# A change to a kernel

A Trainium2 kernel in Tile. Each change is traced through the code before it is run; then its result is given, and at the end why.

## The inputs

From the reference program:

~~~python
D_MODEL = 1024
BATCH = 1
SEQ = 1024
DEPTH = 2
EPS = 1e-6
MEM_LEN = 256
N_BRANCH = 4
A_WIDTH = 256
A_GROUPS = 4
A_GROUP_DIM = A_WIDTH // A_GROUPS
A_CHUNK = 128
B_HEADS = 8
B_NOPE = 64
B_ROPE = 32
B_QK_DIM = B_NOPE + B_ROPE
B_VDIM = 64
B_Q_RANK = 768
B_KV_RANK = 256
B_WIDTH = B_HEADS * B_VDIM
ATTN_BLOCK = 128
ROPE_THETA = 10000.0
C_WIDTH = 256
C_GROUP = 16
C_GROUPS = C_WIDTH // C_GROUP
C_STATE = 64
M_HEADS = 4
M_HEAD_DIM = 64
M_WIDTH = M_HEADS * M_HEAD_DIM
IN_SIZES = (A_WIDTH, A_WIDTH, A_WIDTH,
            B_Q_RANK, B_KV_RANK, B_ROPE, B_WIDTH,
            C_WIDTH, C_WIDTH,
            M_WIDTH, M_WIDTH,
            N_BRANCH * D_MODEL)
IN_WIDTH = sum(IN_SIZES)
kernel_name = "hybrid_gated_gmlp_mla_s5_memxattn"
~~~

The reference program's inputs, by name, type and shape:

~~~text
x: float32 [1, 1024, 1024]
mem: float32 [1, 256, 1024]
positions: int32 [1, 1024]
norm_g: float32 [2, 1024]
w_in: float32 [2, 1024, 7456]
b_merge: float32 [2, 4096]
a_norm_g: float32 [2, 256]
a_w_s: float32 [2, 4, 128, 128]
a_b_s: float32 [2, 4, 128]
b_q_norm_g: float32 [2, 768]
b_kv_norm_g: float32 [2, 256]
b_w_uq: float32 [2, 768, 768]
b_w_ukv: float32 [2, 256, 1024]
b_qk_g_q: float32 [2, 96]
b_qk_g_k: float32 [2, 96]
c_a_re: float32 [2, 16, 64]
c_a_im: float32 [2, 16, 64]
c_log_dt: float32 [2, 16]
c_b_re: float32 [2, 16, 64, 16]
c_b_im: float32 [2, 16, 64, 16]
c_c_re: float32 [2, 16, 16, 64]
c_c_im: float32 [2, 16, 16, 64]
c_d: float32 [2, 256]
c_w_glu: float32 [2, 256, 256]
c_b_glu: float32 [2, 256]
m_norm_g: float32 [2, 1024]
m_w_kv: float32 [2, 1024, 512]
m_qk_g_q: float32 [2, 64]
m_qk_g_k: float32 [2, 64]
w_br_a: float32 [2, 256, 1024]
w_br_b: float32 [2, 512, 1024]
w_br_c: float32 [2, 256, 1024]
w_br_m: float32 [2, 256, 1024]
w_out: float32 [2, 1024, 1024]
~~~

## The kernel

This version passes the check below. Parts that the changes do not touch are left out, as marked.

~~~python
import math
from contextlib import ExitStack
import concourse.bass as bass
import concourse.tile as tile
from concourse import mybir
from concourse.masks import make_identity
F32 = mybir.dt.float32
F32R = mybir.dt.float32r
BF16 = mybir.dt.bfloat16
I32 = mybir.dt.int32
AF = mybir.ActivationFunctionType
ALU = mybir.AluOpType
AX = mybir.AxisListType
MUL, ADD, SUB = ALU.mult, ALU.add, ALU.subtract
P = 128
D = 1024
S = 1024
EPS = 1e-6
NEG = -1.0e30
TWO_PI = 2.0 * math.pi
C1 = 6.28125
C2 = 1.9350051879882812e-3
C3 = TWO_PI - C1 - C2
MAGIC = 12582912.0
GELU_C = math.sqrt(2.0 / math.pi)
GELU_A = 0.044715
QK_SCALE = 96.0 ** -0.5
M_SCALE = 64.0 ** -0.5
B_CKV, B_CQ, B_CIN, B_BG, B_MG, B_CG, B_AU, B_AG, B_MQ, B_MRG = 0, 2, 8, 10, 14, 16, 18, 20, 22, 24
BR_KT = (2, 4, 2, 2)
BR_OFF = (0, 2, 6, 8)
CONSTS = (("norm_g", 8), ("b_merge", 32), ("gq_norm", 6), ("gkv_norm", 2), ("b_glu", 2), ("gm_norm", 8), ("gmq", 1), ("gmk", 1),
          ("b_s", 4), ("c_d", 16), ("c_a_re", 8), ("c_a_im", 8), ("c_log_dt", 8), ("gq_nope", 1), ("gk_nope", 1),
          ("gq_x1", 1), ("gq_x2", 1), ("gk_rope", 32))
class Trunk:
    def __init__(self, ctx, tc, a, out, depth):
        self.tc, self.nc, self.a, self.out, self.L = tc, tc.nc, a, out, depth
        mk = lambda **k: ctx.enter_context(tc.tile_pool(**k))
# ... lines 39 to 48 left out
        self.nid = 0
    def _n(self, base):
        self.nid += 1
        return f"{base}_{self.nid}"
    def U(self, base="u", dt=F32):
        n = self._n(base)
        return self.up.tile([P, 1024], dt, tag="u", name=n)
    def C(self, shape, base, dt=F32):
        n = self._n(base)
        return self.cp.tile(shape, dt, tag=n, name=n)
    def ss(self, n, base="s"):
        assert n <= 64
        t = self.sp.tile([P, 64], F32, tag="ss", name=self._n(base))
        return t[:, :n]
    def mm(self):
        return self.pmm.tile([P, 1024], F32, tag="mm", name=self._n("mm"))
    def tr(self):
        return self.ptr.tile([P, 512], F32, tag="tr", name=self._n("tr"))
    def pv(self):
        return self.ppv.tile([P, 512], F32, tag="pv", name=self._n("pv")) if self.ppv else self.tr()
    def psum(self, ctx, first):
        mk = lambda n, b: ctx.enter_context(self.tc.tile_pool(name=n, bufs=b, space=bass.MemoryType.PSUM))
        self.pbg = mk("pbg", 2 if first else 1)
        self.ppv = None if first else mk("ppv", 1)
    def tt(self, out, x, y, op, eng=None):
        (eng or self.nc.vector).tensor_tensor(out=out, in0=x, in1=y, op=op)
    def ts(self, out, x, s1, op0, s2=None, op1=None, eng=None):
        kw = {} if op1 is None else {"op1": op1}
        (eng or self.nc.vector).tensor_scalar(out=out, in0=x, scalar1=s1, scalar2=s2, op0=op0, **kw)
    def stt(self, out, x, s, y, op0, op1):
        self.nc.vector.scalar_tensor_tensor(out=out, in0=x, scalar=s, in1=y, op0=op0, op1=op1)
    def act(self, out, x, f, **k):
        self.nc.scalar.activation(out, x, f, **k)
    def split(self, hi, lo, src, gain=None, sub_eng=None):
        if gain is None:
            self.act(hi, src, AF.Copy)
            self.tt(lo, src, hi.bitcast(F32), SUB, eng=sub_eng)
        elif isinstance(gain, float):
            self.act(hi, src, AF.Copy, scale=gain)
            self.stt(lo, src, gain, hi.bitcast(F32), MUL, SUB)
        else:
            self.act(hi, src, AF.Identity, scale=gain)
            self.stt(lo, src, gain, hi.bitcast(F32), MUL, SUB)
    def rsqrt(self, x, n):
        y, h, t = self.ss(n, "ry"), self.ss(n, "rh"), self.ss(n, "rt")
        self.ts(y.bitcast(I32), x.bitcast(I32), 1, ALU.arith_shift_right)
        self.ts(y.bitcast(I32), y.bitcast(I32), -1, MUL, 0x5F3759DF, ADD)
        self.ts(h, x, -0.5, MUL)
        for _ in range(3):
            self.tt(t, y, y, MUL)
            self.tt(t, t, h, MUL)
            self.stt(y, t, 1.5, y, ADD, MUL)
        return y
    def sincos(self, sin, cos, x, n, tmp):
        k, r, b = tmp
        self.ts(k, x, 1.0 / TWO_PI, MUL, MAGIC, ADD)
        self.ts(k, k, MAGIC, SUB)
        self.stt(r, k, -C1, x, MUL, ADD)
        self.stt(r, k, -C2, r, MUL, ADD)
        self.stt(r, k, -C3, r, MUL, ADD)
        self.ts(r, r, math.pi, ALU.min, -math.pi, ALU.max)
        self.act(sin, r, AF.Sin)
        self.stt(b, r, -1.0, r, MUL, ALU.max)
        self.act(cos, b, AF.Sin, scale=-1.0, bias=self.half_pi)
    def wsplit(self, ap, n, gains=None, keep=False, bg=False, raw=None, eng=None):
        raw = (self.wraw(bg) if raw is None else raw)[:, :n]
        self.nc.sync.dma_start(out=raw, in_=ap)
        hi, lo = (self.U("wkh", F32R), self.U("wkl", F32R)) if keep else self.wpair(bg)
        if gains is None:
            self.nc.vector.tensor_copy(hi[:, :n], raw)
            self.tt(lo[:, :n], raw, hi[:, :n].bitcast(F32), SUB, eng=eng or self.nc.gpsimd)
        else:
            m = n // len(gains)
            for k, g in enumerate(gains):
                sl = slice(k * m, (k + 1) * m)
                self.split(hi[:, sl], lo[:, sl], raw[:, sl], gain=g)
        return hi, lo
    def spread(self, out, rows):
        for k in range(2):
            self.nc.sync.dma_start(out=out[k * 64:k * 64 + 64], in_=rows[k:k + 1].to_broadcast([64, S]))
    def wraw(self, bg=False):
        if bg:
            return self.bp.tile([P, 1024], F32, tag="br", bufs=1, name=self._n("br"))
        return self.wp.tile([P, 1024], F32, tag="wr", name=self._n("wr"))
    def wpair(self, bg=False):
        pool, x = (self.bp, "b") if bg else (self.wp, "w")
        return [pool.tile([P, 1024], F32R, tag=x + t, name=self._n(x + t)) for t in "hl"]
    def mmr(self, out, lhsT, rhs, start, stop):
        self.nc.tensor.matmul(out, lhsT, rhs, start=start, stop=stop)
    def block(self, w, xs, nkt):
        ps = self.mm()
        self.block_into(ps, w, 0, xs, nkt)
        return ps
    def block_into(self, ps, w, woff, xs, nkt, kts=None):
        hi, lo = w
        for kt in kts or range(nkt):
            sl = slice(woff + kt * P, woff + (kt + 1) * P)
            xh, xl = xs[kt]
            for j, (wa, xa) in enumerate(((hi, xh), (hi, xl), (lo, xh))):
                for h in range(2):
                    self.mmr(ps[:, h * 512:(h + 1) * 512], wa[:, sl], xa[:, h * 512:(h + 1) * 512],
                             kt == 0 and j == 0, kt == nkt - 1 and j == 2)
    def half_block(self, ps, w, xs, hs):
        hi, lo = w
        for kt in range(8):
            sl = slice(kt * P, (kt + 1) * P)
            xh, xl = xs[kt]
            self.mmr(ps, hi[:, sl], xh[:, hs], kt == 0, False)
            self.mmr(ps, hi[:, sl], xl[:, hs], False, False)
            self.mmr(ps, lo[:, sl], xh[:, hs], False, kt == 7)
    def cm(self, l, bi, xs):
        return self.block(self.wsplit(self.a["w_cm"][l, bi], 1024), xs, 8)
    def load_consts(self):
        a, L = self.a, self.L
        n = a["consts"].shape[1]
        pk = self.C([P, n], "consts")
        self.nc.sync.dma_start(out=pk, in_=a["consts"])
        at = 0
        for name, w in CONSTS:
            setattr(self, name, pk[:, at:at + w * L])
            at += w * L
        self.invf = pk[:, at:at + 16]
        self.invf_col = pk[:, at + 16:at + 17]
    def setup(self):
        nc, a, L = self.nc, self.a, self.L
        C = self.C
        self.ident = C([P, P], "ident")
        make_identity(nc, self.ident)
        self.identb = C([P, P], "identb", BF16)
        make_identity(nc, self.identb)
        self.ones = C([P, 1], "ones")
        nc.vector.memset(self.ones, 1.0)
        self.onesr = C([P, P], "onesr", F32R)
        nc.vector.tensor_copy(self.onesr, self.ones.to_broadcast([P, P]))
        self.zerob = C([P, P], "zerob", BF16)
        nc.gpsimd.memset(self.zerob, 0.0)
        self.maskb = C([P, P], "maskb", BF16)
        nc.gpsimd.memset(self.maskb, 0.0)
        nc.gpsimd.affine_select(out=self.maskb, in_=self.maskb, pattern=[[-1, P]], compare_op=ALU.is_ge,
                                fill=NEG, base=0, channel_multiplier=1)
        self.half_pi = C([P, 1], "hpi")
        nc.gpsimd.memset(self.half_pi, math.pi / 2)
        cols = self.U("cols")
        nc.gpsimd.memset(cols[:, 0:36], 0.0)
        self.sel2 = C([P, 2], "sel2")
        for sel, n, w in ((cols[:, 6:8], 2, 64),):
            nc.gpsimd.memset(sel, 1.0)
            nc.gpsimd.affine_select(out=sel, in_=sel, pattern=[[-w, n]], compare_op=ALU.is_ge, fill=0.0,
                                    base=0, channel_multiplier=1)
            nc.gpsimd.affine_select(out=sel, in_=sel, pattern=[[w, n]], compare_op=ALU.is_ge, fill=0.0,
                                    base=w - 1, channel_multiplier=-1)
        nc.vector.reduce_sum(out=cols[:, 16:24], in_=self.ident.rearrange("p (f h) -> p h f", f=16), axis=AX.X)
        nc.gpsimd.memset(cols[:, 34:35], 1.0)
        nc.vector.tensor_copy(self.sel2, cols[:, 6:8])
        self.selr = C([P, 36], "selr", F32R)
        nc.vector.tensor_copy(self.selr, cols[:, 0:36])
        self.cscr = self.dp.tile([256, 8, P], F32, name="cscr")
        self.yscr = self.dp.tile([256, 8, P], F32, name="yscr")
        self.gscr = self.dp.tile([2, P, S], F32, name="gscr")
        self.qscr = self.dp.tile([2, P, S], F32, name="qscr")
        self.xscr = self.dp.tile([8, P, S], F32, name="xscr")
        self.kscr = self.dp.tile([96, 8, S], F32, name="kscr")
        self.vscr = self.dp.tile([8, P, 8, 64], F32, name="vscr")
        self.q2scr = self.dp.tile([96, 8, S], F32, name="q2scr")
        self.rkscr = self.dp.tile([64, P], F32, name="rkscr")
        self.tabscr = self.dp.tile([2, P, S], F32, name="tabscr")
        self.ybscr = self.dp.tile([4, P, S], F32, name="ybscr")
        self.bgscr = self.dp.tile([len(BG), P, S], F32, name="bgscr")
        self.ysscr = self.dp.tile([8, P, S], F32, name="ysscr")
        self.riscr = self.dp.tile([6, 16, P], F32, name="riscr")
        self.ymscr = self.dp.tile([2, P, S], F32, name="ymscr")
    def setup_tables(self):
        nc, a, L = self.nc, self.a, self.L
        C = self.C
# ... lines 223 to 227 left out
        self.shscr = self.dp.tile([P, S], F32, name="shscr")
# ... lines 229 to 301 left out
    def make_xg(self, l, c, xt):
        hi, lo = self.U(f"xh{c}", F32R), self.U(f"xl{c}", F32R)
        self.split(hi, lo, xt, gain=self.norm_g[:, l * 8 + c:l * 8 + c + 1])
        if c == 0:
            self.xacc = self.wraw(True)
            self.xg = []
            if l == 0:
                self.tt(self.xacc, xt, xt, MUL, eng=self.nc.gpsimd)
            else:
                self.act(self.xacc, xt, AF.Square)
        else:
            sq = self.U("xsq")
            self.act(sq, xt, AF.Square)
            self.tt(self.xacc, self.xacc, sq, ADD, eng=self.nc.gpsimd)
        self.xg.append((hi, lo))
    def tok_sums(self, acc, nt=8):
        ps = self.pv()
        for t in range(nt):
            self.nc.tensor.matmul(ps[:, t:t + 1], acc[:, t * P:(t + 1) * P], self.ones, start=True, stop=True)
        return ps[:, :nt]
    def inv_rms(self, sums, n, width, pre=None):
        m = self.ss(n, "ms")
        if pre is None:
            self.ts(m, sums, 1.0 / width, MUL, EPS, ADD)
            return self.rsqrt(m, n)
        q = self.ss(n, "q")
        self.tt(q, pre, pre, MUL)
        self.tt(m, sums, q, MUL)
        self.ts(m, m, 1.0 / width, MUL, EPS, ADD)
        r = self.rsqrt(m, n)
        self.tt(r, r, pre, MUL)
        return r
    def keep(self, src, n, base):
        t = self.lp.tile([P, n], F32, tag=base, name=self._n(base))
        self.nc.vector.tensor_copy(t, src)
        return t
    def x_stats(self):
        self.rs = self.keep(self.inv_rms(self.tok_sums(self.xacc), 8, D), 8, "rs")
    def x_rows(self):
        hi, lo = self.U("dgh", F32R), self.U("dgl", F32R)
        v = lambda x: x.rearrange("p (t j) -> p t j", t=8)
        wide = lambda x: x.unsqueeze(2).to_broadcast([P, 8, P])
        ident = self.ident.unsqueeze(1).to_broadcast([P, 8, P])
        rh = self.ss(8, "rsh").bitcast(F32R)
        rl = self.ss(8, "rsl")
        nc = self.nc
        nc.vector.tensor_copy(rh, self.rs)
        self.tt(rl, self.rs, rh.bitcast(F32), SUB)
        self.tt(v(hi), ident, wide(rh.bitcast(F32)), MUL)
        self.tt(v(lo), ident, wide(rl), MUL)
        ps = self.mm()
        for h in range(2):
            hs = slice(h * 512, (h + 1) * 512)
            self.mmr(ps[:, hs], self.onesr, hi[:, hs], True, False)
            self.mmr(ps[:, hs], self.onesr, lo[:, hs], False, True)
        self.rsb = self.U("rsb")
        self.act(self.rsb, ps, AF.Copy)
    def s5_small(self, l):
        nc, a = self.nc, self.a
# ... lines 361 to 386 left out
    def s5_tables(self, l, q):
# ... lines 388 to 409 left out
        cst = hv(self.U("cst"))
# ... lines 411 to 417 left out
        ps = self.pv()
# ... lines 419 to 422 left out
        G = gs[:, q * 128:(q + 1) * 128]
        self.act(G, ps[:, 0:128], AF.Copy)
        mst, shift = self.U("mst"), self.U("shift")
# ... lines 426 to 433 left out
        ph = hv(self.U("ph"))
# ... lines 435 to 463 left out
    def s5_input(self, l):
        w = self.wcin if l == 0 else [self.wsplit(self.a["w_cm"][l, B_CIN + b], 1024) for b in range(2)]
        ps = [self.mm() for _ in range(2)]
        for kt in range(8):
            for b in range(2):
                self.block_into(ps[b], w[b], 0, self.xg, 8, (kt,))
        res = []
        for b in range(2):
            cr = self.U("cr")
            self.act(cr, ps[b], AF.Copy)
            res.append(cr)
        return res
    def s5_spread(self, cin):
        for b, cr in enumerate(cin):
            ct = self.U("ct")
            self.tt(ct.rearrange("p (s j) -> p j s", s=8), cr.rearrange("p (j s) -> p j s", s=8),
                    self.rsb.rearrange("p (j s) -> p j s", s=8), MUL)
            self.nc.sync.dma_start(out=self.cscr[b * P:(b + 1) * P].rearrange("c s j -> c (s j)"), in_=ct)
    def s5_scan(self, l, q, tabs):
        nc = self.nc
        cst, wst, mst, (c, s) = tabs
        su = self.U("su")
        U8 = su.rearrange("p (g j) -> p g j", g=8)
        nc.sync.dma_start(out=su, in_=self.cscr.rearrange("(g c) s j -> c s g j", c=16)[:, :, q * 8:q * 8 + 8, :])
        hv = lambda z: (z[:, 0:512], z[:, 512:1024])
        ps = self.mm()
# ... lines 490 to 502 left out
        self.tt(a2, a2, a1, SUB)
        for p4 in range(4):
            pr = 4 * q + p4
            sl = slice(p4 * P, (p4 + 1) * P)
            r = self.r8[:, l * 8 + pr:l * 8 + pr + 1].to_broadcast([P, P])
            nc.vector.tensor_tensor_scan(out=a1[:, sl], data0=r, data1=a0[:, sl], initial=0.0, op0=MUL, op1=ADD)
            nc.vector.tensor_tensor_scan(out=a3[:, sl], data0=r, data1=a2[:, sl], initial=0.0, op0=MUL, op1=ADD)
        xr, xi = hv(self.U("sx"))
        self.tt(a0, a1, c, MUL)
        self.tt(a2, a3, s, MUL)
        self.tt(xr, a0, a2, SUB)
        self.tt(a0, a1, s, MUL)
        self.tt(a2, a3, c, MUL)
        self.tt(xi, a0, a2, ADD)
        y = self.U("sy")
        for q4 in range(2):
            ps = self.tr()
            for k in range(4):
                g8 = q4 * 4 + k
                g = q * 8 + g8
                p4, ph = g8 // 2, slice((g % 2) * 64, (g % 2) * 64 + 64)
                o = ps[:, k * P:(k + 1) * P]
                nc.tensor.matmul(o, mst[:, g8 * P:(g8 + 1) * P], U8[:, g8, :], start=True, stop=False)
                nc.tensor.matmul(o[:, 1:P], cst[0][ph, p4 * P:(p4 + 1) * P], xr[ph, p4 * P:p4 * P + 127], start=False, stop=False)
                nc.tensor.matmul(o[:, 1:P], cst[1][ph, p4 * P:(p4 + 1) * P], xi[ph, p4 * P:p4 * P + 127], start=False, stop=True)
                self.stt(y[:, g8 * P:(g8 + 1) * P], U8[:, g8, :], self.c_d[:, l * 16 + g:l * 16 + g + 1], o, MUL, ADD)
        nc.sync.dma_start(out=self.yscr.rearrange("(g c) s j -> c s g j", c=16)[:, :, q * 8:q * 8 + 8, :], in_=y)
    def s5_glu(self, l):
        nc = self.nc
        yg, ys = [], []
        for b in range(2):
            y, tmp = self.U("yc"), self.U("gct")
            nc.sync.dma_start(out=y, in_=self.yscr[b * P:(b + 1) * P].rearrange("c s j -> c (s j)"))
            self.gelu2(y, y, tmp)
            hi, lo = self.U("gch", F32R), self.U("gcl", F32R)
            self.split(hi, lo, y, gain=0.5)
            yg.append((hi, lo))
            ys.append(y)
        w = self.wsplit(self.a["c_w_glu"][l], 512)
        for b in range(2):
            ps = self.mm()
            self.block_into(ps, w, b * 256, yg, 2)
            sg = self.U("glu")
            self.act(sg, ps, AF.Tanh, scale=0.5, bias=self.bg_half[:, l * 2 + b:l * 2 + b + 1])
            self.stt(sg, sg, 1.0, ys[b], ADD, MUL)
            nc.sync.dma_start(out=self.gscr[b], in_=sg)
    def mem_kv(self, l):
        nc, a = self.nc, self.a
        mh, ml, msum = [], [], []
        mrd = self.U("mrd")
        for h in range(2):
# ... lines 554 to 556 left out
            self.split(hi, lo, raw)
            sq = self.U("msq")
            self.act(sq, raw, AF.Square)
            rd = mrd[:, h * 256:(h + 1) * 256]
            nc.vector.reduce_sum(out=rd, in_=sq.rearrange("p (b m) -> p m b", b=4), axis=AX.X)
            mh.append(hi)
            ml.append(lo)
            msum.append(rd)
        self.tt(msum[0], msum[0], msum[1], ADD)
        rsm = self.keep(self.inv_rms(self.tok_sums(msum[0], 2), 2, D), 2, "rsm")
        ps = self.mm()
        for c in range(4):
            gains = [self.gm_norm[:, l * 8 + 2 * c + k:l * 8 + 2 * c + k + 1] for k in range(2)]
            wh, wl = self.wsplit(a["m_w_kv"][l, c], 1024, gains)
            for k in range(2):
                kt = 2 * c + k
                for j, (xa, wa) in enumerate(((mh, wh), (ml, wh), (mh, wl))):
                    for mt in range(2):
                        self.mmr(ps[:, mt * 512:(mt + 1) * 512],
                                 xa[kt // 4][:, (kt % 4) * 256 + mt * P:(kt % 4) * 256 + (mt + 1) * P],
                                 wa[:, k * 512:(k + 1) * 512], kt == 0 and j == 0, kt == 7 and j == 2)
        pv = ps.rearrange("p (t w) -> p t w", t=2)
        sq = self.U("ksq")
        sqv = sq[:, 0:512].rearrange("p (t w) -> p t w", t=2)
        self.act(sqv, pv[:, :, 0:256], AF.Square)
        ssk = self.ss(8, "ssk")
        nc.vector.reduce_sum(out=ssk.rearrange("p (t h) -> p t h", t=2),
                             in_=sqv.rearrange("p t (h d) -> p t h d", h=4), axis=AX.X)
        pre = self.ss(8, "pre")
# ... lines 586 to 603 left out
        nc.gpsimd.memset(kl[64:128].bitcast(F32), 0.0)
        for hh in range(2):
            hs = slice(hh * 64, hh * 64 + 64)
            src = pst[hs].rearrange("p (q m) -> p q m", q=2)
            d = lambda t, r: t[r].rearrange("p (q h m) -> p h q m", q=2, h=2)[:, hh]
            for r in (slice(0, 64), slice(64, 128)):
                self.act(d(k2, r), src, AF.Identity, scale=g[hs])
            self.stt(d(kl, slice(0, 64)), src, g[hs], d(k2, slice(0, 64)).bitcast(F32), MUL, SUB)
    def mq_stage(self, l):
        nc = self.nc
        ssm, sqs = self.ss(32, "ssm"), []
        for p in range(2):
            ps = self.cm(l, B_MQ + p, self.xg)
            sq = self.U("mqsq")
            self.act(sq, ps, AF.Square)
            q = self.U("mq")
            self.ts(q, ps, self.gmq[:, l:l + 1], MUL)
            nc.sync.dma_start(out=self.qscr[p], in_=q)
            sqs.append(sq)
        for p in range(2):
            nc.vector.tensor_copy(ssm.rearrange("p (t h) -> p t h", t=8)[:, :, 2 * p:2 * p + 2], self.head_sums(sqs[p], self.sel2, 2))
        pre = self.ss(32, "pre")
        nc.vector.tensor_copy(pre.rearrange("p (t h) -> p t h", t=8), self.rs.unsqueeze(2).to_broadcast([P, 8, 4]))
        r = self.inv_rms(ssm, 32, 64, pre)
        self.mqs = self.lp.tile([P, 32], F32, tag="mqs", name=self._n("mqs"))
        self.ts(self.mqs, r, M_SCALE, MUL)
    def krope(self, l):
# ... lines 631 to 637 left out
        ps = self.mm()
        for kt in range(8):
            xh, xl = self.xg[kt]
            for h in range(2):
                hs = slice(h * 512, (h + 1) * 512)
                if kt:
                    self.mmr(ps[0:32, hs], w[:, kt, 0], xl[:, hs], False, False)
# ... lines 645 to 649 left out
        pt = self.tr()
# ... lines 651 to 658 left out
        self.sspe = self.lp.tile([P, 8], F32, tag="sspe", name=self._n("sspe"))
        nc.vector.reduce_sum(out=self.sspe, in_=k2, axis=AX.X)
        self.krot = self.lp.tile([P, 8, 32], F32, tag="krot", name=self._n("krot"))
# ... lines 662 to 666 left out
    def rope_key_tables(self, l):
        rt = self.U("rt")[:, 0:512].rearrange("p (n t a f) -> p n t a f", n=2, t=8, a=2)
        g = self.gk_rope[:, l * 32:(l + 1) * 32]
        res = []
        for k, tab in enumerate((self.cos, self.sin)):
            for h in range(2):
                self.tt(rt[:, k, :, h, :], tab.rearrange("p (t f) -> p t f", t=8),
                        g[:, h * 16:h * 16 + 16].unsqueeze(1).to_broadcast([P, 8, 16]), MUL)
            res.append(rt[:, k].rearrange("p t a f -> p t (a f)"))
        return res
    def rope_query_setup(self):
        nc = self.nc
        c, s = self.U("ropec"), self.U("ropes")
        pos, x = self.U("pos", I32), self.U("ang")
        nc.sync.dma_start(out=pos, in_=self.a["pos_b"])
        nc.vector.tensor_copy(x, pos)
        self.ts(x, x, self.invf_col, MUL)
        self.sincos(s, c, x, S, [self.U("rk"), self.U("rr"), self.U("rb")])
        for k, t in enumerate((c, s)):
            nc.sync.dma_start(out=self.tabscr[k], in_=t)
    def rope_query_tables(self):
        res = []
        for k in range(2):
            t = self.U("ropet")
            self.nc.sync.dma_start(out=t, in_=self.tabscr[k])
            res.append(t)
        return res
    def latents(self, l, first, n, base, gain, between=()):
        res = []
        for b in range(n):
            ps = self.cm(l, first + b, self.xg)
            if b < len(between):
                for f in between[b]:
                    f()
            hi, lo = self.U(f"{base}h{b}", F32R), self.U(f"{base}l{b}", F32R)
            if b == 0:
                acc = self.U(base + "acc")
                self.act(acc, ps, AF.Square)
            else:
                sq = self.U(base + "sq")
                self.act(sq, ps, AF.Square)
                self.tt(acc, acc, sq, ADD, eng=self.nc.gpsimd)
            self.split(hi, lo, ps, gain=gain[:, l * n + b:l * n + b + 1])
            res.append((hi, lo))
        return res, acc
    def head_sums(self, sq, sel, n):
        ps = self.pv()
        for t in range(8):
            self.nc.tensor.matmul(ps[:, t * n:(t + 1) * n], sq[:, t * P:(t + 1) * P], sel, start=True, stop=True)
        return ps[:, 0:8 * n].rearrange("p (t h) -> p t h", t=8)
    def q_stage(self, l, qacc):
        nc = self.nc
        c, s = self.rope_query_tables()
        w = lambda b: self.wsplit(self.a["b_w_uq"][l, b], 768)
        g = [t[:, l:l + 1] for t in (self.gq_x1, self.gq_x2)]
        dst = self.q2scr
# ... lines 723 to 725 left out
        t1, o2 = s, c
        self.stt(o1, ps1, g[0], c, MUL, MUL)
        self.stt(t2, ps1, g[0], s, MUL, MUL)
        self.stt(t1, ps2, g[1], s, MUL, MUL)
        self.stt(o2, ps2, g[1], c, MUL, MUL)
        self.tt(o1, o1, t1, SUB, eng=nc.gpsimd)
        self.tt(o2, o2, t2, ADD, eng=nc.gpsimd)
        sq1, sq2 = self.U("qsq"), self.U("qsq")
        self.act(sq1, ps1, AF.Square)
        self.act(sq2, ps2, AF.Square)
        self.tt(sq1, sq1, sq2, ADD)
        for x, o in enumerate((o1, o2)):
            nc.sync.dma_start(out=dst[64 + 16 * x:80 + 16 * x].rearrange("f h s -> (f h) s"), in_=o)
        rows = [self.tr() for _ in range(2)]
        def sums(sq, at, first=False, last=False):
            hi, lo = self.U("sqh", F32R), self.U("sql", F32R)
            self.split(hi, lo, sq)
            for k, part in enumerate((hi, lo)):
                for h in range(2):
                    self.mmr(rows[h][0:10], self.selr[:, at:at + 10], part[:, h * 512:(h + 1) * 512], first and k == 0, last and k == 1)
        sqs = [(sq1, 16)]
        for p in range(4):
            ps = self.block(w(2 + p), self.cq, 6)
            sq = self.U("qsq")
            self.act(sq, ps, AF.Square)
            q = self.U("q")
            self.ts(q, ps, self.gqk[:, l:l + 1], MUL)
            for hh in range(2):
                nc.sync.dma_start(out=dst[0:64, 2 * p + hh], in_=q[hh * 64:hh * 64 + 64])
            sums(*sqs[p], first=p == 0)
            if p == 1:
                sums(qacc, 26)
            sqs.append((sq, 6 - 2 * p))
        sums(*sqs[4], last=True)
        row = self.U("row")
        for h in range(2):
            self.act(row[0:10, h * 512:(h + 1) * 512], rows[h][0:10], AF.Copy)
        pt = self.mm()
        for t in range(8):
            nc.tensor.transpose(pt[:, t * 10:(t + 1) * 10], row[0:10, t * P:(t + 1) * P], self.ident[0:10, 0:10])
        pv = pt[:, 0:80].rearrange("p (t m) -> p m t", t=8)
        alq = self.inv_rms(pv[:, 8], 8, 768, self.rs)
        pre, ssq = self.ss(64, "pre"), self.ss(64, "ssq")
        v3 = lambda x: x.rearrange("p (h t) -> p h t", h=8)
        nc.vector.tensor_copy(v3(pre), alq.unsqueeze(1).to_broadcast([P, 8, 8]))
        nc.vector.tensor_copy(v3(ssq), pv[:, 0:8])
        r = self.inv_rms(ssq, 64, 96, pre)
        qs = self.lp.tile([P, 64], F32, tag="qs", name=self._n("qs"))
        self.ts(qs, r, QK_SCALE, MUL)
        nqs = self.lp.tile([P, 64], F32, tag="nqs", name=self._n("nqs"))
        self.ts(nqs, r, -QK_SCALE, MUL)
        self.qs, self.nqs = [[t[:, 16 * p:16 * p + 16] for p in range(4)] for t in (qs, nqs)]
    def v_stage(self, l):
        nc = self.nc
        wh, wl = self.wsplit(self.a["b_w_v"][l], 1024)
        for t in range(8):
            ps = self.tr()
            xsl = slice(t * P, (t + 1) * P)
            for kt in range(2):
                wsl = slice(kt * 512, (kt + 1) * 512)
                xh, xl = self.ckv[kt]
                self.mmr(ps, xh[:, xsl], wh[:, wsl], kt == 0, False)
# ... lines 788 to 791 left out
            nc.sync.dma_start(out=self.vscr[:, :, t, :].rearrange("h p d -> p h d"), in_=vt[:, 0:512].rearrange("p (h d) -> p h d", h=8))
    def k_stage(self, l, between):
        nc = self.nc
        w = self.wsplit(self.a["b_w_k"][l], 1024)
        kraw, sqs = [], []
        ssk = self.lp.tile([P, 64], F32, tag="ss64", name=self._n("ssk"))
        def sums(p):
            nc.vector.tensor_copy(ssk[:, p * 16:(p + 1) * 16].rearrange("p (h t) -> p t h", h=2),
                                  self.head_sums(sqs[p], self.sel2, 2))
        for p in range(4):
            ps = self.mm()
            self.block_into(ps, w, p * 256, self.ckv, 2)
            sq = self.U("ksq")
            self.act(sq, ps, AF.Square)
            sqs.append(sq)
            kr = self.U("kraw")
            self.act(kr, ps, AF.Copy)
            kraw.append(kr)
            if p:
                sums(p - 1)
        between()
        sums(3)
        v3 = lambda x: x.rearrange("p (h t) -> p h t", h=8)
        b8 = self.bkv.unsqueeze(1).to_broadcast([P, 8, 8])
        bb = self.ss(64, "bb")
        self.tt(v3(bb), b8, b8, MUL)
        self.tt(ssk, ssk, bb, MUL)
        self.tt(v3(ssk), v3(ssk), self.sspe.unsqueeze(1).to_broadcast([P, 8, 8]), ADD)
        self.ts(ssk, ssk, 1.0 / 96.0, MUL, EPS, ADD)
        rk = self.keep(self.rsqrt(ssk, 64), 64, "qs")
        fk = self.ss(64, "fk")
        self.tt(v3(fk), v3(rk), b8, MUL)
        pt = self.tr()
        nc.tensor.transpose(pt[0:64, 0:P], fk, self.ident)
        fr = self.U("fkr")[0:64, 0:P]
        nc.vector.tensor_copy(fr, pt[0:64, 0:P])
        nc.sync.dma_start(out=self.rkscr, in_=fr)
        rows = self.rkscr.rearrange("(h t) j -> h (t j)", h=8)
        rbs = []
        for p in range(4):
# ... lines 832 to 851 left out
    def fetch(self, src, pair=None, raw=None, sub_eng=None):
        n = src.shape[0]
        raw = self.wraw() if raw is None else raw
        self.nc.sync.dma_start(out=raw[0:n], in_=src)
        hi, lo = pair or (self.U("fh", F32R), self.U("fl", F32R))
        self.split(hi[0:n], lo[0:n], raw[0:n], sub_eng=sub_eng or self.nc.gpsimd)
        return hi, lo
    def load_head(self, h):
        k = self.fetch(self.kscr[:, h])
        raw, v = self.wraw(), self.U("v", F32R)
        raw = raw[:, 0:512]
        self.nc.sync.dma_start(out=raw, in_=self.vscr[h].rearrange("p t d -> p (t d)"))
        vv = v.rearrange("p (t k d) -> p k t d", t=8, k=2)
        self.split(vv[:, 0], vv[:, 1], raw.rearrange("p (t d) -> p t d", t=8), sub_eng=self.nc.gpsimd)
        return k, v
    def load_q(self, h):
        return self.fetch(self.q2scr[:, h], self.wpair())
# ... lines 869 to 872 left out
        res = []
# ... lines 874 to 892 left out
    def attn_probs(self, scores):
        pts = []
        for ps, n, nm, sc, sm in scores:
            pr = self.U("pr")
            self.act(pr[:, 0:n], ps[:, 0:n], AF.Exp, bias=nm, scale=sc, accum_out=sm)
            pts.append(pr)
        return pts
    def sum_rows(self, sums, dst):
        nc = self.nc
        ri = self.ss(16, "ri")
        nc.vector.reciprocal(out=ri, in_=sums)
        pt = self.tr()
        nc.tensor.transpose(pt[0:16, 0:P], ri, self.ident)
        rows = self.U("rows")
        nc.vector.tensor_copy(rows[0:16, 0:P], pt[0:16, 0:P])
        nc.sync.dma_start(out=dst, in_=rows[0:16, 0:P])
    def attn_values(self, hh, b, pts, v, y, mid):
        nc = self.nc
        if b % 2 == 0:
            self.acc = self.pv()
        o = self.acc[:, (b % 2) * 256:(b % 2 + 1) * 256]
        def turn(s2):
            pt = self.tr()
            for sj in range(2):
                st = 2 * s2 + sj
                for j in range(2):
                    d = pt[:, sj * 256 + j * P:sj * 256 + (j + 1) * P]
                    if st > 2 * b + j:
                        self.mmr(d, self.zerob, self.identb, True, True)
                    else:
                        nc.tensor.transpose(d, pts[j][:, st * P:(st + 1) * P], self.ident)
            pu = self.U("pT", F32R)
            self.split(pu[:, 0:512], pu[:, 512:1024], pt)
            return pu
        def add(s2, pu):
            for sj in range(2):
                st = 2 * s2 + sj
                vs = v[:, st * P:(st + 1) * P]
                ph, pl = pu[:, sj * 256:sj * 256 + 256], pu[:, 512 + sj * 256:512 + sj * 256 + 256]
                self.mmr(o, vs, ph, st == 0, False)
                self.mmr(o, vs, pl, False, st == 2 * b + 1)
# ... lines 934 to 945 left out
    def fold(self, y, o, hh):
        a, b = slice(hh * 64, hh * 64 + 64), slice(64 - hh * 64, 128 - hh * 64)
        tmp = self.yp.tile([P, 512], F32, tag="yt", name=self._n("yt"))
        self.act(tmp[a], o[b], AF.Copy)
        self.tt(y[a], o[a], tmp[a], ADD)
    def mem_q(self, head):
        nc = self.nc
        raw, q = self.wraw(), self.U("mq", F32R)
        hs = slice(head % 2 * 64, head % 2 * 64 + 64)
        for k in range(2):
            nc.sync.dma_start(out=raw[k * 64:k * 64 + 64], in_=self.qscr[head // 2, hs])
        self.act(q, raw, AF.Copy)
        self.tt(q[64:128], raw[64:128], q[64:128].bitcast(F32), SUB)
        return q
# ... lines 960 to 963 left out
        ps = self.mm()
# ... lines 965 to 974 left out
    def mem_probs(self, scores, sm):
        ps, nm, sc = scores
        pr = self.U("mpr")
        for j in range(4):
            self.act(pr[:, j * 256:(j + 1) * 256], ps[:, j * 256:(j + 1) * 256], AF.Exp,
                     bias=nm[:, j:j + 1], scale=sc[:, j:j + 1], accum_out=sm[:, j:j + 1])
        return pr
# ... lines 982 to 997 left out
    def mem_attention(self, l):
        steps = [(h, c) for h in range(4) for c in range(2)]
        qts = {}
        msum = self.lp.tile([P, 64], F32, tag="ss64", name=self._n("msum"))
        sums = [msum[:, 16 * p:16 * p + 16] for p in range(2)]
        def front(i):
            h, c = steps[i]
            at = h % 2 * 8 + 4 * c
            return self.mem_probs(self.mem_scores(h, c, qts[h]), sums[h // 2][:, at:at + 4])
# ... lines 1007 to 1020 left out
    def attention(self, l):
        steps = [(h, b) for h in range(8) for b in range(4)]
        kv, qts, ys = {}, {}, {}
        sums = self.lp.tile([P, 64], F32, tag="ss64", name=self._n("asum"))
        def load(i):
            if i >= len(steps):
                return
            h, b = steps[i]
            if b == 0:
                qts[h] = self.load_q(h)
                kv[h] = self.load_head(h)
        def scores(i):
            h, b = steps[i]
            self.asum = sums[:, h // 2 * 16:h // 2 * 16 + 16]
            return self.attn_scores(h, b, qts[h], kv[h][0])
# ... lines 1036 to 1044 left out
            def mid():
                if nxt is not None:
                    box.append(self.attn_probs(nxt))
# ... lines 1048 to 1053 left out
    def cmn(self, l, bi):
        t = self.U("cmn")
        self.tt(t, self.cm(l, bi, self.xg), self.rsb, MUL)
        return t
    def background(self, l, bi, bias=None, y=None, ri=None, dst=None):
        nc = self.nc
        ft = lambda n, dt=F32: self.fp.tile([P, S], dt, tag="ft", name=self._n(n))
# ... lines 1061 to 1064 left out
        for h in range(2):
            hs = slice(h * 512, (h + 1) * 512)
            with low():
                ps = self.pbg.tile([P, 512], F32, tag="bg", name=self._n("bg"))
# ... lines 1069 to 1089 left out
    def bg_gate(self, l, br, b):
        bi = {1: B_BG, 2: B_CG, 3: B_MG}[br] + b
        y = {1: self.ybscr, 2: self.gscr, 3: self.ymscr}[br][b]
        ri = {1: 0, 2: 0, 3: 4}[br] + b
        self.background(l, bi, y=y, ri=self.riscr[ri], dst=self.ysscr[BR_OFF[br] - 2 + b])
    def bg_merge(self, l, i, c):
        at = l * 32 + 8 * i + c
        self.background(l, B_MRG + 8 * i + c, bias=self.bm_half[:, at:at + 1], dst=self.bgscr[BG.index((i, c))])
    def gated(self, br, own):
        ys = []
        for b in range(BR_KT[br]):
            pair = None
            if b < min(own, 2):
                pair = self.wpair(True)
            elif b < own:
                pair = [self.fp.tile([P, S], F32R, tag="ft", name=self._n("ys")) if 2 * b + k < 7 else self.U("ys", F32R)
                        for k in range(2)]
            ys.append(self.fetch(self.ysscr[BR_OFF[br] - 2 + b], pair, self.wraw(True), self.nc.vector))
        return ys
    def silu2(self, l, bi):
        x = self.cmn(l, bi)
        sg = self.U("sg")
        self.act(sg, x, AF.Tanh, scale=0.5)
        self.stt(sg, sg, 1.0, x, ADD, MUL)
        return sg
    def gelu2(self, out, x, tmp):
        self.act(tmp, x, AF.Square)
        self.ts(tmp, tmp, GELU_A, MUL, 1.0, ADD)
        self.tt(tmp, tmp, x, MUL)
        self.act(tmp, tmp, AF.Tanh, scale=GELU_C)
        self.stt(out, tmp, 1.0, x, ADD, MUL)
# ... lines 1121 to 1199 left out
        per = 8 // kt
# ... lines 1201 to 1204 left out
        res = None
        def weights(c):
            off = (BR_OFF[i] * 8 + c * kt) * P
            return self.wsplit(self.a["w_br"][l][:, off:off + 1024], 1024, keep=True, raw=self.wraw(last),
                               eng=nc.vector if first and c == 0 else None)
# ... lines 1210 to 1244 left out
        xs = [self.U("x") for _ in range(8)]
# ... lines 1246 to 1269 left out
            def scan(q):
                self.s5_scan(l, q, st[q])
            def glu():
                self.s5_glu(l)
# ... lines 1274 to 1320 left out
NU = 38
AH = (6, 4, 3)
NBW = 2
LOW = 100000
BG = [(1, c) for c in range(8)] + [(3, c) for c in range(6, 8)]
NB1 = 9
NB2 = 10
def trunk_kernel(tc, a, out, depth=2):
    with ExitStack() as ctx:
        t = Trunk(ctx, tc, a, out, depth)
        t.lp = ctx.enter_context(tc.tile_pool(name="lp", bufs=1))
        t.run()
def _layout(i):
    import numpy as np
    f = {k: np.asarray(v) for k, v in i.items()}
    L = f["w_in"].shape[0]
    A = np.ascontiguousarray
# ... lines 1338 to 1346 left out
    def pcol(v, n):
        return A(v.reshape(L, n, P).transpose(2, 0, 1).reshape(P, L * n))
# ... lines 1349 to 1354 left out
    r["gmq"] = A(np.tile(f["m_qk_g_q"].T, (2, 1)))
    r["gmk"] = A(np.tile(f["m_qk_g_k"].T, (2, 1)))
    r["b_s"] = A(f["a_b_s"].transpose(2, 0, 1).reshape(P, L * 4))
    r["c_d"] = A(np.repeat(f["c_d"].reshape(L, 16, 16).transpose(2, 0, 1).reshape(16, L * 16), 8, axis=0))
    r["gq_nope"] = np.tile(f["b_qk_g_q"][:, :64].T, (2, 1))
    r["gk_nope"] = np.tile(f["b_qk_g_k"][:, :64].T, (2, 1))
# ... lines 1361 to 1363 left out
    def st(v):
        return A(v.reshape(L, 8, 2, 64).transpose(2, 3, 0, 1).reshape(P, L * 8))
# ... lines 1366 to 1369 left out
    def stb(v):
        return v.reshape(L, 8, 2, 64, 16).transpose(0, 2, 3, 1, 4).reshape(L, P, 128)
# ... lines 1372 to 1375 left out
    at = 0
# ... lines 1377 to 1380 left out
    def kmaj(v, kt):
        return A(v.reshape(L, kt, P, -1).transpose(0, 2, 1, 3).reshape(L, P, -1))
    def blocks(v, kt, n):
        return A(v.reshape(L, kt, P, -1, n).transpose(0, 3, 2, 1, 4).reshape(L, -1, P, kt * n))
# ... lines 1385 to 1407 left out
def kernel(**inputs):
# ... lines 1409 to 1414 left out
    for name, v in arrs.items():
        arrays[f"in_{name}_dram"] = v
        aps[name] = nc.dram_tensor(f"in_{name}_dram", v.shape, mybir.dt.from_np(v.dtype), kind="ExternalInput").ap()
    out = nc.dram_tensor("out_0_dram", (8, P, S), F32, kind="ExternalOutput").ap()
    with tile.TileContext(nc) as tc:
        trunk_kernel(tc, aps, out)
    res = run_bass_kernel_spmd(nc, [arrays], core_ids=[0])
# ... lines 1422 to 1424 left out
~~~

## The check

Each version is built for the chip and then run in the instruction-level simulator with its race detector on. The run must end, and the outputs must be finite and agree with the reference within bounds. A version can fail by a data race, a semaphore race, a deadlock, NaN or inf, wrong values, a read of memory that it has not written, or a refusal by the build. The simulator fills memory that was never written with NaN and refuses most reads of bytes that still belong to an earlier tile. Tile gives a tile its slot at its first write; tiles of one tag take their slots in the order in which the code first writes them, while other ready work may be reordered; a deadlock over slots is found when the kernel is built.

## Change 1, to the kernel above

~~~diff
--- before.py
+++ after.py
@@ -190,7 +190,9 @@
         nc.gpsimd.memset(self.half_pi, math.pi / 2)
         cols = self.U("cols")
         nc.gpsimd.memset(cols[:, 0:36], 0.0)
-        self.sel2 = C([P, 2], "sel2")
+        self.sel2, self.one1 = C([P, 32], "sel2"), C([P, 32], "one1")
+        nc.gpsimd.memset(self.one1, 0.0)
+        nc.gpsimd.memset(self.one1[:, 0:1], 1.0)
         for sel, n, w in ((cols[:, 6:8], 2, 64),):
             nc.gpsimd.memset(sel, 1.0)
             nc.gpsimd.affine_select(out=sel, in_=sel, pattern=[[-w, n]], compare_op=ALU.is_ge, fill=0.0,
@@ -199,7 +201,8 @@
                                     base=w - 1, channel_multiplier=-1)
         nc.vector.reduce_sum(out=cols[:, 16:24], in_=self.ident.rearrange("p (f h) -> p h f", f=16), axis=AX.X)
         nc.gpsimd.memset(cols[:, 34:35], 1.0)
-        nc.vector.tensor_copy(self.sel2, cols[:, 6:8])
+        nc.vector.memset(self.sel2, 0.0)
+        nc.vector.tensor_copy(self.sel2[:, 0:2], cols[:, 6:8])
         self.selr = C([P, 36], "selr", F32R)
         nc.vector.tensor_copy(self.selr, cols[:, 0:36])
         self.cscr = self.dp.tile([256, 8, P], F32, name="cscr")
@@ -314,11 +317,32 @@
             self.act(sq, xt, AF.Square)
             self.tt(self.xacc, self.xacc, sq, ADD, eng=self.nc.gpsimd)
         self.xg.append((hi, lo))
-    def tok_sums(self, acc, nt=8):
+    def quad(self, parts):
         ps = self.pv()
-        for t in range(nt):
-            self.nc.tensor.matmul(ps[:, t:t + 1], acc[:, t * P:(t + 1) * P], self.ones, start=True, stop=True)
-        return ps[:, :nt]
+        w = parts[0][0][1].shape[1]
+        for j in range(len(parts[0])):
+            for i, part in enumerate(parts):
+                sel, x = part[j]
+                self.nc.tensor.matmul(ps[32 * i:32 * i + 32, 0:w], sel, x, start=j == 0, stop=j == len(part) - 1)
+        rows = self.U("srow")
+        self.act(rows[:, 0:w], ps[:, 0:w], AF.Copy)
+        return rows[:, 0:w]
+    def turn(self, rows):
+        pt = self.tr()
+        n = rows.shape[1] // P
+        for k in range(n):
+            self.nc.tensor.transpose(pt[:, k * P:(k + 1) * P], rows[:, k * P:(k + 1) * P], self.ident)
+        return pt[:, 0:n * P].rearrange("p (t r) -> p t r", t=n)
+    def tok_sums(self, accs, nt=8):
+        if nt < 4:
+            ps = self.pv()
+            for t in range(nt):
+                self.nc.tensor.matmul(ps[:, t:t + 1], accs[0][:, t * P:(t + 1) * P], self.ones, start=True, stop=True)
+            return ps[:, :nt]
+        v = self.turn(self.quad([[(self.one1, x[:, i * 256:(i + 1) * 256]) for x in accs] for i in range(4)]))
+        res = self.ss(8, "toks")
+        self.nc.vector.tensor_copy(res.rearrange("p (i k) -> p k i", k=2), v[:, :, 0:128:32])
+        return res
     def inv_rms(self, sums, n, width, pre=None):
         m = self.ss(n, "ms")
         if pre is None:
@@ -336,7 +360,7 @@
         self.nc.vector.tensor_copy(t, src)
         return t
     def x_stats(self):
-        self.rs = self.keep(self.inv_rms(self.tok_sums(self.xacc), 8, D), 8, "rs")
+        self.rs = self.keep(self.inv_rms(self.tok_sums([self.xacc]), 8, D), 8, "rs")
     def x_rows(self):
         hi, lo = self.U("dgh", F32R), self.U("dgl", F32R)
         v = lambda x: x.rearrange("p (t j) -> p t j", t=8)
@@ -519,12 +543,16 @@
             ps = self.tr()
             for k in range(4):
                 g8 = q4 * 4 + k
+                nc.tensor.matmul(ps[:, k * P:(k + 1) * P], mst[:, g8 * P:(g8 + 1) * P], U8[:, g8, :], start=k == 0, stop=False)
+            for x, (z, xs) in enumerate(((cst[0], xr), (cst[1], xi))):
+                for k in range(4):
+                    p4, ph = (q4 * 4 + k) // 2, slice(k % 2 * 64, k % 2 * 64 + 64)
+                    nc.tensor.matmul(ps[:, k * P + 1:(k + 1) * P], z[ph, p4 * P:(p4 + 1) * P], xs[ph, p4 * P:p4 * P + 127],
+                                     start=False, stop=x == 1 and k == 3)
+            for k in range(4):
+                g8 = q4 * 4 + k
                 g = q * 8 + g8
-                p4, ph = g8 // 2, slice((g % 2) * 64, (g % 2) * 64 + 64)
                 o = ps[:, k * P:(k + 1) * P]
-                nc.tensor.matmul(o, mst[:, g8 * P:(g8 + 1) * P], U8[:, g8, :], start=True, stop=False)
-                nc.tensor.matmul(o[:, 1:P], cst[0][ph, p4 * P:(p4 + 1) * P], xr[ph, p4 * P:p4 * P + 127], start=False, stop=False)
-                nc.tensor.matmul(o[:, 1:P], cst[1][ph, p4 * P:(p4 + 1) * P], xi[ph, p4 * P:p4 * P + 127], start=False, stop=True)
                 self.stt(y[:, g8 * P:(g8 + 1) * P], U8[:, g8, :], self.c_d[:, l * 16 + g:l * 16 + g + 1], o, MUL, ADD)
         nc.sync.dma_start(out=self.yscr.rearrange("(g c) s j -> c s g j", c=16)[:, :, q * 8:q * 8 + 8, :], in_=y)
     def s5_glu(self, l):
@@ -563,7 +591,7 @@
             ml.append(lo)
             msum.append(rd)
         self.tt(msum[0], msum[0], msum[1], ADD)
-        rsm = self.keep(self.inv_rms(self.tok_sums(msum[0], 2), 2, D), 2, "rsm")
+        rsm = self.keep(self.inv_rms(self.tok_sums([msum[0]], 2), 2, D), 2, "rsm")
         ps = self.mm()
         for c in range(4):
             gains = [self.gm_norm[:, l * 8 + 2 * c + k:l * 8 + 2 * c + k + 1] for k in range(2)]
@@ -620,8 +648,9 @@
             self.ts(q, ps, self.gmq[:, l:l + 1], MUL)
             nc.sync.dma_start(out=self.qscr[p], in_=q)
             sqs.append(sq)
-        for p in range(2):
-            nc.vector.tensor_copy(ssm.rearrange("p (t h) -> p t h", t=8)[:, :, 2 * p:2 * p + 2], self.head_sums(sqs[p], self.sel2, 2))
+        v = self.turn(self.quad([[(self.sel2, sqs[i % 2][:, i // 2 * 512:i // 2 * 512 + 512])] for i in range(4)]))
+        for i in range(4):
+            nc.vector.tensor_copy(ssm.rearrange("p (u t h) -> p u t h", u=2, t=4)[:, i // 2, :, 2 * (i % 2):2 * (i % 2) + 2], v[:, :, 32 * i:32 * i + 2])
         pre = self.ss(32, "pre")
         nc.vector.tensor_copy(pre.rearrange("p (t h) -> p t h", t=8), self.rs.unsqueeze(2).to_broadcast([P, 8, 4]))
         r = self.inv_rms(ssm, 32, 64, pre)
@@ -692,28 +721,22 @@
             res.append(t)
         return res
     def latents(self, l, first, n, base, gain, between=()):
-        res = []
+        res, acc = [], []
         for b in range(n):
             ps = self.cm(l, first + b, self.xg)
             if b < len(between):
                 for f in between[b]:
                     f()
             hi, lo = self.U(f"{base}h{b}", F32R), self.U(f"{base}l{b}", F32R)
-            if b == 0:
-                acc = self.U(base + "acc")
-                self.act(acc, ps, AF.Square)
+            sq = self.U(base + "sq")
+            self.act(sq, ps, AF.Square)
+            if b == 0 or n == 2:
+                acc.append(sq)
             else:
-                sq = self.U(base + "sq")
-                self.act(sq, ps, AF.Square)
-                self.tt(acc, acc, sq, ADD, eng=self.nc.gpsimd)
+                self.tt(acc[0], acc[0], sq, ADD, eng=self.nc.gpsimd)
             self.split(hi, lo, ps, gain=gain[:, l * n + b:l * n + b + 1])
             res.append((hi, lo))
         return res, acc
-    def head_sums(self, sq, sel, n):
-        ps = self.pv()
-        for t in range(8):
-            self.nc.tensor.matmul(ps[:, t * n:(t + 1) * n], sq[:, t * P:(t + 1) * P], sel, start=True, stop=True)
-        return ps[:, 0:8 * n].rearrange("p (t h) -> p t h", t=8)
     def q_stage(self, l, qacc):
         nc = self.nc
         c, s = self.rope_query_tables()
@@ -754,7 +777,7 @@
                 nc.sync.dma_start(out=dst[0:64, 2 * p + hh], in_=q[hh * 64:hh * 64 + 64])
             sums(*sqs[p], first=p == 0)
             if p == 1:
-                sums(qacc, 26)
+                sums(qacc[0], 26)
             sqs.append((sq, 6 - 2 * p))
         sums(*sqs[4], last=True)
         row = self.U("row")
@@ -795,9 +818,6 @@
         w = self.wsplit(self.a["b_w_k"][l], 1024)
         kraw, sqs = [], []
         ssk = self.lp.tile([P, 64], F32, tag="ss64", name=self._n("ssk"))
-        def sums(p):
-            nc.vector.tensor_copy(ssk[:, p * 16:(p + 1) * 16].rearrange("p (h t) -> p t h", h=2),
-                                  self.head_sums(sqs[p], self.sel2, 2))
         for p in range(4):
             ps = self.mm()
             self.block_into(ps, w, p * 256, self.ckv, 2)
@@ -807,10 +827,11 @@
             kr = self.U("kraw")
             self.act(kr, ps, AF.Copy)
             kraw.append(kr)
-            if p:
-                sums(p - 1)
         between()
-        sums(3)
+        for h in range(2):
+            v = self.turn(self.quad([[(self.sel2, sq[:, h * 512:(h + 1) * 512])] for sq in sqs]))
+            for hh in range(2):
+                nc.vector.tensor_copy(ssk.rearrange("p (q a t) -> p a t q", q=4, a=2)[:, hh, 4 * h:4 * h + 4], v[:, :, hh:128:32])
         v3 = lambda x: x.rearrange("p (h t) -> p h t", h=8)
         b8 = self.bkv.unsqueeze(1).to_broadcast([P, 8, 8])
         bb = self.ss(64, "bb")
~~~

### Trace

**Step 1. The hunks.**
- `setup` (two hunks): `sel2` grows to [128, 32], is zeroed on VectorE, and receives `cols[:, 6:8]` in columns 0:2. New `one1` [128, 32] is zeroed on GpSimd with column 0 set to 1.
- New `quad` and `turn`; `tok_sums` takes a list. These touch `pv()` and `tr()` PSUM tiles, tag `u` ("srow") and tag `ss` ("toks").
- `x_stats`: passes `[self.xacc]`.
- `s5_scan`: the twelve matmuls into one `tr` tile are regrouped, with `start` only at k == 0.
- `mem_kv`: passes `[msum[0]]`, nt = 2.
- `mq_stage`: head sums through `quad`/`turn` into `ssm`.
- `latents`: `acc` becomes a list; `head_sums` is removed.
- `q_stage`: `sums(qacc[0], 26)`.
- `k_stage`: `sums` removed; `ssk` filled after `between()`.

**Step 2. Setup.** `one1` and `sel2` are fully written by a memset before the partial write. Both writes of each tile go to one tile, so Tile tracks the write-after-write. The growth is about 250 bytes per partition. Every column that a matmul reads as `lhsT` has a writer.

**Step 3. `quad`.** `lhsT` is [128, 32] fp32 and `x` is [128, w]. The output is `ps[32*i:32*i+32, 0:w]`, starting at partitions 0, 32, 64, 96. The Trainium skill, page "TensorE: Matmul & The Clock Gate", allows column tiles at those four starts. The contraction is 128 rows, so all four share the full row range and differ only in column tile. Can `start=True` for i = 1 clear the bits of i = 0? The cleared region is the bank on the quadrants written, and each i owns one quadrant. With two `accs`, j = 0 starts four groups and j = 1 adds in each. The copy `self.act(rows[:, 0:w], ps[:, 0:w], AF.Copy)` reads 128 partitions by w columns, all written, since 4 × 32 = 128. With w ≤ 512 the output fits one bank.

**Step 4. `turn` and `tok_sums`.** For w = 256, n = 2: two full transposes into `pt[:, 0:128]` and `pt[:, 128:256]`. Nothing accumulates. Then `v[p, k, 32*i]` is the sum for token i·256 + k·128 + p, so t = 2i + k. The destination `"p (i k) -> p k i"` puts it at index 2i + k. For i = 3, k = 1 that is 7, the last. The old layout `ps[:, t]` is kept. In the first phase `pv()` falls back to `tr()`; `ps` is released after the copy to `rows`, before `pt` is first written, so even one slot suffices. The nt = 2 branch is the old loop on `accs[0]`. The caller for the ckv latent lies in `run`, which is left out.

**Step 5. `mq_stage`.** Part i uses `sqs[i % 2]`, token half `i // 2`. `v[p, t, 32*i + hh]` goes to u = i // 2, t, h = 2·(i % 2) + hh. The flat index is u·16 + t·4 + h = (4u + t)·4 + h, matching `"p (t h)"` with t = 8. For i = 3: u = 1, h = 2, 3. All 32 entries are written.

**Step 6. `k_stage`.** The old index was p·16 + h·8 + t. The new view `"p (q a t) -> p a t q"` gives q·16 + a·8 + t. The slice `[:, hh, 4h:4h+4]` is [128, 4 (t), 4 (q)], and `v[:, :, hh:128:32]` is [128, 4 (t), 4 (i)] with i = q. For hh = 1 the rows are 1, 33, 65, 97. Two h by two hh cover 64 entries. All four `sq` tiles now live across `between()` beside four `kraw`, where before only the last one or two did: about three more `u` slots of `NU = 38`. The body of `between` is in `run`, left out, so the peak cannot be formed.

**Step 7. `latents` and `q_stage`.** For n = 2 both squares are kept, one extra live `u` tile. For n = 6, `acc[0]` collects b = 1..5 as before, and `qacc[0]` is that tile. The values are unchanged.

**Step 8. `s5_scan`, written-bits.** `ps` is [128, 512] fp32, exactly one 2 KiB bank. The k = 0 matmul with `start=True` writes 128 partitions and clears the bits of the whole bank. The matmuls k = 1, 2, 3 find clear bits in columns 128:256, 256:384, 384:512 and overwrite. The eight later ones add on columns k·128 + 1 onward. The slice `ph` used `g % 2` with g = 8q + 4·q4 + k, which equals `k % 2`. The sums are right if the writes are ordered.

**Step 9. `s5_scan`, row tiles.** The second loop, q4 = 0, x = 0:
- k = 0: operands on partitions 0:64, output `ps[:, 1:128]`.
- k = 1: operands on partitions 64:128, output `ps[:, 129:256]`.
- k = 2: partitions 0:64, output `ps[:, 257:384]`.
- k = 3: partitions 64:128, output `ps[:, 385:512]`.

Then x = 1 begins again at partitions 0:64. Each matmul has a 64-row contraction, so `ph` selects the row tile: (0, 0) or (64, 0). Each output covers all four quadrants of the same bank. Can two neighbours from different row tiles write that bank at once? The Trainium skill, page "PSUM — Partial Sum Buffer", states that different row tiles must not access one bank at the same time, that software has to synchronise them, and that such writes raise a collision. The TensorE page adds that matmuls on distinct row groups start a few nanoseconds apart and run concurrently; start and end in program order does not exclude overlap. Tile gives two TensorE instructions queue order only, and that is not enough across row tiles. The columns are disjoint, but the rule goes by bank and quadrant.

**Step 10. What ordered them before.** The old loop placed `self.stt(y[...], U8[:, g8, :], ..., o, MUL, ADD)` after each k. That VectorE read of the bank waited on group k, and the first matmul of group k + 1 waited on the read, because Tile serialises same-bank accesses of two engines. So a semaphore chain stood between the 0:64 tile and the 64:128 tile. The change moves all four `stt` after the twelve matmuls, and those waits go with them. Between `ps[:, 1:128]` from rows 0:64 and `ps[:, 129:256]` from rows 64:128 no instruction and no wait remains. The pair repeats seven times per tile, on every q4, q and layer.

**Step 11. Weighing.** The sum helpers keep their layouts and read only written bytes. A slot shortage in tag `u` or an SBUF overflow would show at build, but the printed lines do not establish either. The unsynchronised row-tile pair in `s5_scan` is present on every schedule, since Tile gives the two matmuls queue order only and no wait remains between them. The expected first failure is a PSUM bank conflict between the k = 0 and k = 1 matmuls of the `cst[0]`/`xr` loop, reported by the race detector. A refusal at build for the same pair ranks second, and a pass remains possible if the detector does not model row tiles.

Verdict before the run: it fails with a data race (chance of passing: 30 in 100).

### Result

The version failed with a data race.

~~~text
PsumBankConflict: PSUM bank conflict (core 0): PE WRITE(tr_249_1672) and the earlier PE WRITE(tr_249_1672) both use PSUM bank 4, partitions 0-31, and nothing orders them: the earlier instruction is PE instruction #532 and engine PE is only synchronized with PE instructions through #497. PSUM collision: two Tensor Engine matmuls from different row tiles (stationary operands at SBUF partitions 0 and 64, tiling mode 64x128) write the same PSUM bank quadrant (partitions 0-127 and 0-127) without ordering. The PE array runs different row tiles of one tiling mode concurrently; on trn2 this is NRT error 1004 (PSUM_COLLISION) at 4 or more fp32 columns per matmul and silently wrong sums at 1-2 columns.
Prior Instruction I-1677 :  PE Matmult wait:S[DVE_49]>=259 out=[dt.float32@tr_249_1672_set+1:[[512, 128], [1, 127]]] in=[dt.float32@sx_247_1664_set:[[1024, 64], [1, 127]], dt.float32@cst_161_1216_set:[[1024, 64], [1, 128]]] start_tensor_calc=False stop_tensor_calc=False tile_size=(64, 128) tile_position=(0, 0) 
Current Instruction I-1678 :  PE Matmult out=[dt.float32@tr_249_1672_set+129:[[512, 128], [1, 127]]] in=[dt.float32@sx_247_1664_set+65536:[[1024, 64], [1, 127]], dt.float32@cst_161_1216_set+65536:[[1024, 64], [1, 128]]] start_tensor_calc=False stop_tensor_calc=False tile_size=(64, 128) tile_position=(64, 0) 
~~~

## Trying a fix

Step 9 found this fault: I-1677 (row tile 0, columns from 1) and I-1678 (row tile 64, columns from 129) both write `tr_249_1672`, bank 4. Each row tile needs its own PSUM tile, which keeps the grouped matmuls; full-row `quad` needs no such change.

~~~diff
--- before.py
+++ after.py
@@ -541,17 +541,17 @@
         y = self.U("sy")
         for q4 in range(2):
-            ps = self.tr()
+            ps = [self.tr() for _ in range(2)]
             for k in range(4):
                 g8 = q4 * 4 + k
-                nc.tensor.matmul(ps[:, k * P:(k + 1) * P], mst[:, g8 * P:(g8 + 1) * P], U8[:, g8, :], start=k == 0, stop=False)
+                nc.tensor.matmul(ps[k % 2][:, k * P:(k + 1) * P], mst[:, g8 * P:(g8 + 1) * P], U8[:, g8, :], start=k < 2, stop=False)
             for x, (z, xs) in enumerate(((cst[0], xr), (cst[1], xi))):
                 for k in range(4):
                     p4, ph = (q4 * 4 + k) // 2, slice(k % 2 * 64, k % 2 * 64 + 64)
-                    nc.tensor.matmul(ps[:, k * P + 1:(k + 1) * P], z[ph, p4 * P:(p4 + 1) * P], xs[ph, p4 * P:p4 * P + 127],
-                                     start=False, stop=x == 1 and k == 3)
+                    nc.tensor.matmul(ps[k % 2][:, k * P + 1:(k + 1) * P], z[ph, p4 * P:(p4 + 1) * P], xs[ph, p4 * P:p4 * P + 127],
+                                     start=False, stop=x == 1 and k >= 2)
             for k in range(4):
                 g8 = q4 * 4 + k
                 g = q * 8 + g8
-                o = ps[:, k * P:(k + 1) * P]
+                o = ps[k % 2][:, k * P:(k + 1) * P]
                 self.stt(y[:, g8 * P:(g8 + 1) * P], U8[:, g8, :], self.c_d[:, l * 16 + g:l * 16 + g + 1], o, MUL, ADD)
         nc.sync.dma_start(out=self.yscr.rearrange("(g c) s j -> c s g j", c=16)[:, :, q * 8:q * 8 + 8, :], in_=y)
~~~

Even k stays in one bank and odd k in another, so no bank receives both row tiles. `start=k < 2` clears each bank once; k = 2 and 3 then overwrite their clear columns. A reused slot waits for the `stt` reads. The new need is two live `tr` slots, which `rows` in `q_stage` already holds together. A caller in left-out lines that holds one, or a later hidden fault in the sums, remains a risk. Chance of passing: 85 in 100.

The patched version passed the check.

The pass confirms that keeping the two row tiles in separate PSUM tiles removes the reported conflict; the patched version was not run on a chip. The patch cures the fault and adds no wait between the two row tiles. It gives up the single tile and single `start` per `q4`: two `tr` slots are open at once, and the slot count lies in left-out lines. Separate tiles are one remedy, not the only one: a wait between the two row tiles' writes, as before the change, would also remove the conflict.

## Why change 1 failed

The rule comes from the Trainium skill, page "PSUM — Partial Sum Buffer": different row tiles of one tiling mode must not write one bank and quadrant at once, disjoint columns or not, and software must order them. Before the change, the `self.stt` read after each k supplied that order. A chip would meet the fault too: at 127 columns per matmul, that page gives error 1004.

The trace in hindsight. The trace's forecast was right, by the real cause. Steps 9 and 10 decided it, and the eight alternating matmuls give the seven pairs counted.

Step 6 is loose in "only the last one or two did": in program order only `sums(3)` followed `between()`, so it was one, `sqs[3]`; its three extra slots stand.

Steps 4 and 6 rested on `run`, left out. The result settles the doubts of step 11: the build accepted the kernel and the detector models row tiles. The patched version keeps `quad`, `turn` and the longer `u` lifetimes, so the layouts, written bytes and slots that steps 2 to 7 argue for hold in the simulator, though no run tested those hunks alone and none tests the count in step 6. No second fault showed.

To carry over. When matmuls into one PSUM tile are regrouped and the reads by another engine move to the end, list the operand start partitions of all the matmuls that no wait separates, not only of neighbours. Where two row tiles of one tiling mode write the same bank and quadrant with no wait left between them, they can collide even on disjoint columns.
